# A change to a kernel

A Trainium2 kernel in raw Bass. Each change is traced through the code before it is run; then its result is given, and at the end why.

## The inputs

From the reference program:

~~~python
D_MODEL = 1024
BATCH = 1
SEQ = 512
DEPTH = 1
HEAD_DIM = 128
MIX_WIDTH = D_MODEL
GDN_WIDTH = MIX_WIDTH // 2
RET_WIDTH = MIX_WIDTH - GDN_WIDTH
GDN_HEADS = GDN_WIDTH // HEAD_DIM
RET_HEADS = RET_WIDTH // HEAD_DIM
SHORT_CONV = 4
FFN_CONV = 3
D_FF = ((8 * D_MODEL // 3 + 255) // 256) * 256
CHUNK = 64
RET_ROPE_BASE = 10000.0
EPS = 1e-6
IN_SPLITS = (GDN_WIDTH, GDN_WIDTH, GDN_WIDTH, GDN_WIDTH, GDN_HEADS, GDN_HEADS,
             RET_WIDTH, RET_WIDTH, RET_WIDTH, RET_WIDTH)
IN_COLS = 4 * GDN_WIDTH + 2 * GDN_HEADS + 4 * RET_WIDTH
DEPTH_2 = 2
HEAD_DIM_2 = 64
Q_HEADS = 8
KV_HEADS = 2
GROUP = Q_HEADS // KV_HEADS
ATTN_WIDTH = Q_HEADS * HEAD_DIM_2
KV_WIDTH = KV_HEADS * HEAD_DIM_2
WINDOW = 128
BLOCK = 128
POOL_WIDTH = D_MODEL - ATTN_WIDTH
POOL_WINDOWS = (2, 4, 8, 16)
POOL_GROUPS = len(POOL_WINDOWS)
POOL_GC = POOL_WIDTH // POOL_GROUPS
EVEN_IN = ATTN_WIDTH + 2 * KV_WIDTH + ATTN_WIDTH + POOL_WIDTH + POOL_WIDTH
CONV_WIDTH = D_MODEL
CONV_K = 31
def setup_inputs(seed=0):
    out = dict(first_inputs(seed))
    for name, value in second_inputs(seed + 1).items():
        if name != "x":
            out[name + "_2"] = value
    return out
def setup_inputs(seed=0):
    import zlib
    import numpy as np
    out = dict(_drawn_inputs(seed))
    spreads = {}
    factors = {'gdn_norm_w': 4.504, 'mlp_norm_w': 2.939, 'a_sinks_2': 3.802, 'c_ln_b_2': 4.766}
    for name, (base, spread) in spreads.items():
        noise = np.random.default_rng([zlib.crc32(name.encode()), seed]).standard_normal(out[name].shape)
        drawn = base * np.exp(spread * noise) if base else spread * noise
        out[name] = __import__('jax').numpy.asarray(drawn.astype(out[name].dtype))
    for name, factor in factors.items():
        out[name] = (out[name] * factor).astype(out[name].dtype)
    return out
~~~

## The kernel

This version passes the check below. Parts that the changes do not touch are left out, as marked.

~~~python
import math
from contextlib import ExitStack
import numpy as np
import concourse.bass as bass
from concourse import mybir
P = 128
S = 512
D = 1024
KT = D // P
NB = S // P
H = 4
GW = H * P
# ... lines 13 to 17 left out
LN_EXP_SET = 6
# ... lines 19 to 23 left out
CK = 31
# ... lines 25 to 30 left out
MUL, ADD, SUB = ALU.mult, ALU.add, ALU.subtract
# ... lines 32 to 36 left out
    VEC_AT[_name] = _n
    _n += _rows
# ... lines 39 to 55 stand in the diff
        if 0 <= n - 2 * q < 8:
            return q + (n - 2 * q) % 4, (n - 2 * q) // 4
    return n // 2, n % 2
def halves_when_done(u):
    for q in QUADS:
        if 0 <= u - q < 4:
            return 2 * q + 5 + u - q
    for q in WIDE:
        if 0 <= u - q < 4:
            return 2 * q + 8
    return 2 * u + 2
def wide(u):
# ... lines 68 to 73 stand in the diff
    n = 0
    for q in range(p % 2, p + 1, 2):
        n += 3 if U6 <= 2 * q < U7 else 2
    return n
def build(nc, a, const, out, x_t):
    ctx = ExitStack()
    with ctx:
        base = (nc.sbuf_base + 31) // 32 * 32
        def at(name, shape, dt, off):
            return nc.alloc_sbuf_tensor_at(name, shape, dt, offset=base + off)
        def sem(name):
            return ctx.enter_context(nc.semaphore(name))
        RAW = at("raw", [P, 2, KT, 256], F32, 0)
        WH = at("w_hi", [P, 4, 4, P], F32R, 16384)
        WL = at("w_lo", [P, 4, 4, P], F32R, 24576)
        XA = at("x_a", [P, KT, 2, S], F32R, 32768)
        AR = 65536
        G = 204800
        IDENT = at("ident", [P, P], F32, G)
        ONES = at("ones", [P, P], F32, G + 512)
        RSTD = at("rstd", [P, S], F32, G + 1024)
        ACC = at("acc", [P, S], F32, G + 3072)
# ... lines 96 to 98 left out
        DCW = at("dw_conv", [P, CK, KT], F32, G + 6208)
        RCOL = at("rstd_col", [P, NB], F32, G + 7200)
        CB = at("const_bias", [P, 4], F32, G + 7232)
# ... lines 102 to 143 left out
        BETA = SM[:, 3, :]
# ... lines 145 to 152 left out
        RES = at("res", [P, KT, S], F32, AR)
        XB = at("x_b", [P, KT, 2, S], F32R, AR + 16384)
# ... lines 155 to 164 left out
        A3 = AR + 49152
# ... lines 166 to 178 left out
        AS = at("att_small", [P, 8, 8], F32, A3 + 82368)
        SINK = at("sink", [P, QH], F32, A3 + 82624)
# ... lines 181 to 191 stand in the diff
        YTOK = at("y_by_token", [P, NB, D], F32, A3 + 57344)
# ... lines 193 to 200 stand in the diff
        bank_free = sem("bank_free")
        op_src, op_hi, op_lo = sem("op_src"), sem("op_hi"), sem("op_lo")
        sq_ready, acc_done = sem("sq_ready"), sem("acc_done")
        sqw_ready, accw_done = sem("weighted_sq_ready"), sem("weighted_acc_done")
        pre0_mean, pre0_rstd = sem("pre0_mean_ready"), sem("pre0_rstd_ready")
        stat_filled, rstd_ready = sem("stat_filled"), sem("rstd_ready")
        dchain, achain, gchain = sem("dve_step"), sem("act_step"), sem("pool_step")
# ... lines 208 to 211 left out
        par_filled, par_ready = sem("par_filled"), sem("par_ready")
        ones_ready = sem("ones_ready")
        conv_ready, silu_done = sem("gdn_conv_ready"), sem("gdn_silu_done")
# ... lines 215 to 237 left out
        gate_done = sem("gate_silu")
# ... lines 239 to 241 left out
        pt_filled, pt_ready = sem("pt_filled"), sem("pt_ready")
        ov_filled, ov_taken = sem("att_o_filled"), sem("att_o_taken")
# ... lines 244 to 257 stand in the diff
        yinv_ready, yhalf_scaled = sem("y_1_over_rms"), sem("y_half_scaled")
        out0_ready = sem("out_half0_ready")
        rest_filled, rest_taken, ot_ready = sem("x_t_filled"), sem("x_t_taken"), sem("out_ready")
        block = ctx.enter_context(nc.Block())
        def f32(ap):
            return ap.bitcast(F32)
        def vec(name, k=0):
            c = VEC_AT[name] + k
            return VEC[:, c:c + 1]
        @block.sync
        def _(sp):
# ... lines 269 to 427 left out
        def _(gp):
# ... lines 429 to 432 left out
            def unit(u):
                split_lo(2 * u)
                split_lo(2 * u + 1)
# ... lines 436 to 440 left out
            def add_squares(st, k0, k1, squares):
                if k0 == 0 and st > 0:
                    gp.wait_ge(rstd_ready, st)
                for k in range(k0, k1):
                    gp.wait_ge(sq_ready, squares_before(st) + k + 1)
                    if k == 0:
                        nc.gpsimd.tensor_copy(ACC[:, :], squares[:, 0, :]).then_inc(acc_done, 1)
                    else:
                        gp.wait_ge(acc_done, squares_before(st) + k)
                        nc.gpsimd.tensor_tensor(ACC[:, :], ACC[:, :], squares[:, k % 2, :], ADD) \
                            .then_inc(acc_done, 1)
# ... lines 452 to 459 left out
            gp.wait_ge(c2_in, 96)
            nc.gpsimd.tensor_tensor(LB[:, :, :], LOWER.unsqueeze(1).broadcast_to([P, 16, P]),
                                    BETA.unsqueeze(2).broadcast_to([P, 16, P]), MUL).then_inc(lb_ready, 1)
# ... lines 463 to 465 left out
            gp.wait_ge(dexp, 1)
            nc.gpsimd.tensor_tensor(T[:, :, :], T[:, :, :], UPPER.unsqueeze(1).broadcast_to([P, 16, P]),
                                    MUL).then_inc(dt_ready, 1)
            for u in range(17, U3):
                unit(u)
# ... lines 471 to 522 stand in the diff
                nc.gpsimd.tensor_tensor(YTOK[:, b, 0:512], YTOK[:, b, 0:512], REST[:, b, 0:512], ADD) \
                    .then_inc(out0_ready, 1)
        @block.scalar
        def _(act):
            steps = [0]
            def table(n):
                nc.scalar.add_instruction(mybir.InstLoadActFuncSet(
                    name=nc.get_next_instruction_name(), act_func_set_id=n,
                    engine=mybir.EngineType.Activation, ins=[], outs=[]))
            def step(ins):
                steps[0] += 1
                ins.then_inc(achain, 1)
                act.wait_ge(achain, steps[0])
            def split_hi(n, i=None):
# ... lines 537 to 547 left out
            def splits(u):
                if u not in QUADS and u - 1 not in QUADS:
                    split_hi(2 * u + 3)
                if u not in QUADS and u + 1 not in QUADS:
                    split_hi(2 * u + 4)
            def operand_hi(src, dst, scale):
                nc.scalar.activation(dst, src, ACT.Copy, scale=scale).then_inc(op_hi, 1)
            def square(st, k, src, dst):
                if k >= 2:
                    act.wait_ge(acc_done, squares_before(st) + k - 1)
                nc.scalar.activation(dst, src, ACT.Square).then_inc(sq_ready, 1)
            def stat(st):
                table(LN_EXP_SET)
                act.wait_ge(stat_filled, st + 1)
                step(nc.scalar.activation(RSTD[:, :], PS[:, 7, :], ACT.Ln, bias=CB[:, 0:1], scale=1.0 / D))
                nc.scalar.activation(RSTD[:, :], RSTD[:, :], ACT.Exp, scale=-0.5).then_inc(rstd_ready, 1)
# ... lines 564 to 792 left out
            for u in range(U5, U6):
# ... lines 794 to 817 left out
                if j == 9:
                    act.wait_ge(py_filled, 1)
                    for g in range(4):
                        nc.scalar.activation(PL[:, g, :], MX[:, g, :], ACT.Copy,
                                             scale=vec("pool_scale", g)).then_inc(py_taken, 1)
# ... lines 823 to 828 left out
                if j >= 9:
                    g = j - 9
                    act.wait_ge(bank_free, M5 + 14 + g + 1)
                    nc.scalar.activation(GB[:, g, :], GB[:, g, :], ACT.Silu).then_inc(gate_done, 1)
            split_hi(2 * U6 + 2)
            split_hi(2 * U6 + 3)
            act.wait_ge(bank_free, M5 + 18)
            nc.scalar.activation(GB[:, 3, :], GB[:, 3, :], ACT.Silu).then_inc(gate_done, 1)
            for g in range(4):
                act.wait_ge(op_src, 28 + g + 1)
                operand_hi(MIXF[:, 4 + g, :], XB[:, 4 + g, 0, :], 1.0)
            split_hi(2 * U6 + 4)
            split_hi(2 * U6 + 5)
# ... lines 842 to 911 stand in the diff
                                     PS[:, REST_BANK[k % 4], :].rearrange("p (b f) -> p b f", b=NB),
                                     ACT.Copy).then_inc(rest_taken, 1)
            def square_by_token(g, b):
                if b < NB - 1:
                    act.wait_ge(y_done, 3 * g + b + 1)
                else:
                    act.wait_ge(half_done, 2 * U8 + 8 * (g + 1))
# ... lines 919 to 922 left out
            def deviation(b):
                act.wait_ge(yss_ready, b + 1)
                nc.scalar.activation(AS[:, 2, b:b + 1], AS[:, 1, b:b + 1], ACT.Sqrt, bias=CB[:, 0:1],
                                     scale=1.0 / D).then_inc(ysd_ready, 1)
            def scale_first_half(b):
                act.wait_ge(yinv_ready, b + 1)
                nc.scalar.activation(YTOK[:, b, 0:512], YTOK[:, b, 0:512], ACT.Copy,
                                     scale=AS[:, 3, b:b + 1]).then_inc(yhalf_scaled, 1)
# ... lines 931 to 948 left out
        def _(dve):
# ... lines 950 to 952 left out
            def step(ins):
                steps[0] += 1
                ins.then_inc(dchain, 1)
                dve.wait_ge(dchain, steps[0] if late[0] is None else late[0] + steps[0])
            def tile_done(u):
                dve.wait_ge(half_done, halves_when_done(u))
            def operand_lo(f, src, dst_lo, dst_hi, scale=1.0):
                dve.wait_ge(op_hi, f + 1)
                v.scalar_tensor_tensor(out=dst_lo, in0=src, scalar=scale, in1=f32(dst_hi), op0=MUL, op1=SUB) \
                    .then_inc(op_lo, 1)
            def accumulate(st, k, sq):
                n = squares_before(st) + k
                dve.wait_ge(sq_ready, n + 1)
                if k == 0:
                    v.tensor_copy(ACC[:, :], sq).then_inc(acc_done, 1)
                else:
                    dve.wait_ge(acc_done, n)
                    v.tensor_tensor(ACC[:, :], ACC[:, :], sq, ADD).then_inc(acc_done, 1)
# ... lines 971 to 1271 left out
            for u in range(U5, U6):
# ... lines 1273 to 1286 left out
                if n == 16:
                    dve.wait_ge(ov_taken, 8)
                    dve.wait_ge(gate_done, 3)
                    for t in range(4):
                        v.tensor_tensor(MIXF[:, t, :], MIXF[:, t, :], GA[:, t, :], MUL).then_inc(op_src, 1)
                    for t in range(4):
                        operand_lo(32 + t, MIXF[:, t, :], XB[:, t, 1, :], XB[:, t, 0, :])
            dve.wait_ge(py_taken, 4)
            for g in range(5):
                if g < 4:
                    dve.wait_ge(gate_done, 4 + g)
                    v.tensor_tensor(MIXF[:, 4 + g, :], PL[:, g, :], GB[:, g, :], MUL).then_inc(op_src, 1)
                if g >= 1:
                    operand_lo(36 + g - 1, MIXF[:, 3 + g, :], XB[:, 3 + g, 1, :], XB[:, 3 + g, 0, :])
# ... lines 1301 to 1399 stand in the diff
                v.tensor_tensor(YTOK[:, b, g * 512:(g + 1) * 512], PS[:, (M8 + b) % 4, :],
                                WPOST[:, g * 512:(g + 1) * 512], MUL).then_inc(bank_free, 1)
# ... lines 1402 to 1422 left out
        def _(pe):
            mm, tr = nc.tensor.matmul, nc.tensor.transpose
            def operand(f):
                pe.wait_ge(op_hi, f + 1)
                pe.wait_ge(op_lo, f + 1)
            def three(out, w_hi_, w_lo_, x_hi_, x_lo_, first, last):
                mm(out, w_hi_, x_hi_, start=first, stop=False)
                mm(out, w_hi_, x_lo_, start=False, stop=False)
                return mm(out, w_lo_, x_hi_, start=False, stop=last)
            def half_unit(n, out, X, k0, kn, first, last, fill=None, later=None):
# ... lines 1433 to 1440 left out
                ins.then_inc(half_done, 1)
            def deltanet_ssq():
                pe.wait_ge(tokk_ready, 4)
                pe.wait_ge(tokv_ready, 16)
                pe.wait_ge(o_ready, 4)
# ... lines 1446 to 1455 stand in the diff
                                half_unit(2 * q + j, PS[:, (m + j) % 4, :], X, 0, 4, True, False,
                                          fill if j == 0 else None)
# ... lines 1458 to 1464 left out
                if m >= 4:
                    pe.wait_ge(bank_free, m - 3 if mlater is None else mlater + (m - 3))
# ... lines 1467 to 1469 left out
            def wide_half(n, X, fill=None, last_of=None):
# ... lines 1471 to 1478 left out
                for b in range(NB):
                    if k == 0:
                        pe.wait_ge(bank_free, m + b - 3)
                    xh, xl = (X[:, k, q, b * P:(b + 1) * P] for q in range(2))
                    ins = three(PS[:, (m + b) % 4, :], xh, xl, w, wl, k == 0, k == KT - 1)
                    if k == KT - 1 and b < NB - 1 and last_of is not None:
                        ins.then_inc(last_of, 1)
# ... lines 1486 to 1491 stand in the diff
                pe.wait_ge(accw_done, KT)
                mm(PS[:, 6, :], ONES[:, :], ACCW[:, :], start=True, stop=True).then_inc(stat_filled, 1)
            def rstd_columns(n):
                pe.wait_ge(rstd_ready, n)
# ... lines 1496 to 1771 left out
            for u in range(U5, U6):
# ... lines 1773 to 1789 left out
                if j == 9:
# ... lines 1791 to 1793 left out
                    for g in range(4):
                        ins = mm(PS[:, 4 + g, :], PW[:, g, :], PL[:, g, :], start=True, stop=True)
                    ins.then_inc(py_filled, 1)
# ... lines 1797 to 1840 stand in the diff
                for b in range(NB):
                    ins = tr(PS[:, REST_BANK[k % 4], b * P:(b + 1) * P], RES[:, k, b * P:(b + 1) * P],
                             IDENT[:, :])
                ins.then_inc(rest_filled, 1)
            pe.wait_ge(off_ready, 1)
            for k in range(3):
                x_by_token(k)
            pe.wait_ge(var_ready, 1)
# ... lines 1849 to 1903 left out
~~~

## The check

Each version is built for the chip and then run in the instruction-level simulator with its race detector on. The run must end, and the outputs must be finite and agree with the reference within bounds. A version can fail by a data race, a semaphore race, a deadlock, NaN or inf, wrong values, a read of memory that it has not written, or a refusal by the build. The simulator fills memory that was never written with NaN and refuses most reads of bytes that still belong to an earlier tile.

## Change 1, to the kernel above

~~~diff
--- before.py
+++ after.py
@@ -39,17 +39,21 @@
 NVEC = _n
 U1, U2, U3, U4, U5, U6, U7, U8 = 0, 32, 40, 84, 108, 126, 134, 158
 UNITS = 166
-M1, M2, M3, M4, M5, M6, M7, M8 = 0, 32, 40, 84, 92, 110, 118, 142
+M1, M2, M3, M4, M5, M6, M7, M8 = 0, 32, 40, 84, 92, 110, 118, 143
 PAIRS = UNITS // 2
 FILL = {1: 0, 2: 1, 3: 2, 5: 3, 6: 4, 7: 5, 8: 6}
-PE_TAPS = [4, 5, 5, 6, 6, 6, 7, 7]
+TAP_PHASES = 4
+TAP_STEPS = 8
+HEAD = TAP_PHASES * (TAP_STEPS - 1)
+GPW = S + HEAD
+CONV_AFTER = {2 * k + 4: k for k in range(KT)}
+SHIFT_AFTER = 8
+SQUARES_AT = {11: (0, 1), 13: (2, 3), 15: (4,), 17: (5,), 19: (6, 7)}
+SUMS_AFTER = 20
 REST_BANK = [4, 5, 7, 6]
 RET_GAP = [19, 20, 23, 24]
 QUADS = (U1, U2, U6, U7)
-SPLIT_AT = [3, 5, 7]
-SUM_AT = [U7 + n for n in (13, 15, 18, 21, 22, 23)]
 POOL_SQUARES = 5
-SHIFTED_BY_DVE = 3
 WIDE = (12, U8, U8 + 4)
 def unit_half(n):
     for q in QUADS:
@@ -68,6 +72,8 @@
     return any(0 <= u - q < 4 for q in WIDE)
 def split_when_free(p):
     return 4 * p - 2 if 2 * (p - 2) in QUADS else 4 * (p - 1)
+def m7(n):
+    return M7 + n + (1 if n > SHIFT_AFTER else 0)
 def squares_before(st):
     return 8 * (st if st < 3 else st - 1)
 def loads_before(p):
@@ -181,11 +187,17 @@
         SQ3 = at("sq3", [P, 2, S], F32, A3 + 82656)
         Y = at("y", [P, KT, S], F32, A3 + 57344)
         YT = at("y_t", [P, 2, S], F32, A3 + 75776)
-        GPW = S + CK - 1
-        GLU = at("glu", [P, KT, GPW], F32, A3)
+        GLU = at("glu", [P, 2, S], F32, A3)
+        GH = at("glu_hi", [P, 2, GPW], F32R, A3 + 4096)
+        GL = at("glu_lo", [P, 2, GPW], F32R, A3 + 8416)
+        DCWH = at("tap_hi", [P, 32, KT], F32R, A3 + 12736)
+        DCWL = at("tap_lo", [P, 32, KT], F32R, A3 + 13760)
+        EYE32 = at("eye32", [P, 32], F32, A3 + 14784)
         CV = at("conv", [P, KT, S], F32, A3 + 17344)
+        SQ5 = at("sq5", [P, KT, S], F32, A3 + 17344)
+        LSQ = at("ln_sq", [P, 2, S], F32, A3 + 33728)
         GT3 = at("gate3", [P, KT, S], F32, A3 + 57344)
-        DG = at("tap_diag", [P, sum(PE_TAPS), P], F32, AR + 16384)
+        TW = at("tap_w", [P, 4, 2, TAP_STEPS, P], F32R, AR + 16384)
         ABUF = at("a_buf", [P, 4, S], F32, A3 + 41920)
         CT = at("c_t", [P, 2, S], F32, A3 + 50112)
         REST = at("x_by_token", [P, NB, D], F32, A3)
@@ -193,8 +205,11 @@
         WPOST = at("post_w", [P, D], F32, A3 + 75776)
         PS = ctx.enter_context(nc.psum_tensor("ps", [P, 8, S], F32))
         MX = PS[:, 4:8, :]
-        MEAN = ABUF[:, 0, :]
-        OFF = ABUF[:, 3, :]
+        MEAN = CT[:, 0, :]
+        OFF = CT[:, 1, :]
+        DSUM = SQ3[:, 0, :]
+        SSUM = SQ3[:, 1, :]
+        RLN = LSQ[:, 0, :]
         raw_in = [sem("raw_in0"), sem("raw_in1")]
         w_hi, w_lo = sem("w_hi_ready"), sem("w_lo_ready")
         half_done = sem("half_done")
@@ -244,14 +259,15 @@
         pool_ready, py_filled, py_taken = sem("pooled_ready"), sem("pool_y_filled"), sem("pool_y_taken")
         ff_prod, ff_hi, ff_lo = sem("ff_product"), sem("ff_hi"), sem("ff_lo")
         sig_done = sem("sigmoid_done")
-        diag_ready, glu_ready = sem("tap_diag_ready"), sem("glu_ready")
-        cv_filled, cv_ready = sem("conv_part_filled"), sem("conv_ready")
-        mean_ready, off_ready, var_ready = sem("mean_ready"), sem("mean_off_ready"), sem("var_ready")
-        centered, centered_last, shifted = sem("ln_centered"), sem("ln_centered_last"), sem("ln_shifted")
-        cv_added = sem("conv_added")
-        ln_added, scaled = sem("ln_square_added"), sem("layer7_scaled")
+        tap_rounded, tap_parts = sem("tap_hi_ready"), sem("tap_parts_ready")
+        tapw_ready, glu_ready = sem("tap_weights_ready"), sem("glu_ready")
+        g_hi, g_lo = sem("glu_hi_ready"), sem("glu_lo_ready")
+        cv_filled, cv_copied, cv_ready = sem("conv_filled"), sem("conv_phase_copied"), sem("conv_ready")
+        shift_sum, shift_filled = sem("shift_sum_ready"), sem("shift_filled")
+        off_ready, var_ready = sem("mean_off_ready"), sem("var_ready")
+        centered, lsq_ready, lsq_added = sem("ln_centered"), sem("ln_square_ready"), sem("ln_square_added")
+        acc5_ready, dsum_ready, lnsum_filled = sem("pre1_squares_added"), sem("ln_dsum_ready"), sem("ln_sums_filled")
         ln_in, ln_done = sem("ln_in"), sem("ln_silu")
-        cm_filled = sem("mean_filled")
         vt_filled, vt_ready = sem("att_v_filled"), sem("att_v_ready")
         wpost_in, y_done, ysq_done = sem("post_w_in"), sem("y_block_done"), sem("y_squared")
         yss_ready, ysd_ready = sem("y_sum_ready"), sem("y_deviation_ready")
@@ -471,52 +487,39 @@
             with gp.Fori(0, 11) as i:
                 for j in range(8):
                     split_lo(2 * U3 + j, i * 8)
-            def scale(n):
-                if n == 0:
-                    gp.wait_ge(rstd_ready, 6)
-                gp.wait_ge(bank_free, M7 + n + 1)
-                t = ABUF[:, n % 4, :] if n < 16 else GT3[:, n - 16, :]
-                nc.gpsimd.tensor_tensor(t, t, RSTD[:, :], MUL).then_inc(scaled, 1)
+            def tap_parts_made():
+                gp.wait_ge(op_hi, 40)
+                nc.gpsimd.memset(f32(GH[:, :, 0:HEAD]), 0.0).then_inc(tap_parts, 1)
+                nc.gpsimd.memset(f32(GL[:, :, 0:HEAD]), 0.0).then_inc(tap_parts, 1)
+                nc.gpsimd.memset(f32(DCWH[:, 0, :]), 0.0).then_inc(tap_parts, 1)
+                nc.gpsimd.memset(f32(DCWL[:, 0, :]), 0.0).then_inc(tap_parts, 1)
+                nc.gpsimd.tensor_copy(EYE32[:, :], IDENT[:, 0:32]).then_inc(tap_parts, 1)
+                for r in range(1, 4):
+                    gp.wait_ge(tap_parts, 4 + r)
+                    nc.gpsimd.tensor_tensor(EYE32[:, :], EYE32[:, :], IDENT[:, 32 * r:32 * r + 32], ADD) \
+                        .then_inc(tap_parts, 1)
+                gp.wait_ge(tap_rounded, 1)
+                nc.gpsimd.tensor_tensor(DCWL[:, 1:32, :], DCW[:, :, :], f32(DCWH[:, 1:32, :]), SUB) \
+                    .then_inc(tap_parts, 1)
+                gp.wait_ge(tap_parts, 9)
+            def tap_weights(k):
+                if k == 0:
+                    gp.wait_ge(half_done, 2 * U7)
+                if k >= 4:
+                    gp.wait_ge(cv_filled, k - 3)
+                for part, taps in enumerate((DCWH, DCWL)):
+                    nc.gpsimd.tensor_tensor(TW[:, k % 4, part, :, :].rearrange("p j (q c) -> p (j q) c", c=32),
+                                            EYE32[:, :].unsqueeze(1).broadcast_to([P, 32, 32]),
+                                            f32(taps[:, :, k]).unsqueeze(2).broadcast_to([P, 32, 32]), MUL) \
+                        .then_inc(tapw_ready, 1)
+            tap_weights_at = {U7 + 1: 0, U7 + 2: 1, U7 + 4: 2, U7 + 5: 3, U7 + 7: 4, U7 + 9: 5, U7 + 11: 6, U7 + 13: 7}
             for u in range(U4, UNITS):
-                if u == U7 + 1:
-                    add_squares(5, 0, SPLIT_AT[0], SQ3)
                 split_lo(2 * u)
-                if u == U7 + 1:
-                    add_squares(5, SPLIT_AT[0], POOL_SQUARES, SQ3)
-                if u == U8 + 1:
-                    gp.wait_ge(mean_ready, 1)
-                    for k in range(KT - 1):
-                        nc.gpsimd.tensor_tensor(CV[:, k, :], CV[:, k, :], MEAN, SUB).then_inc(centered, 1)
-                n = u - 2 - U7
-                if 1 <= n < 24:
-                    scale(n)
                 split_lo(2 * u + 1)
-                if n == 0:
-                    scale(n)
-                if u in SUM_AT:
-                    k = 1 + SUM_AT.index(u)
-                    gp.wait_ge(cv_ready, k + 1)
-                    if k >= 2:
-                        gp.wait_ge(cv_added, k - 1)
-                    nc.gpsimd.tensor_tensor(ACC[:, :], CV[:, 0, :] if k == 1 else ACC[:, :], CV[:, k, :], ADD) \
-                        .then_inc(cv_added, 1)
-                if u == U8 + 1:
-                    gp.wait_ge(off_ready, 1)
-                    gp.wait_ge(centered, KT - 1)
-                    gp.wait_ge(centered_last, 1)
-                    gp.wait_ge(ln_added, KT)
-                    for k in range(SHIFTED_BY_DVE, KT):
-                        nc.gpsimd.tensor_tensor(CV[:, k, :], CV[:, k, :], OFF, SUB).then_inc(shifted, 1)
-                k = u - U7 - 2
-                if 0 <= k < KT:
-                    if k == 0:
-                        gp.wait_ge(half_done, 2 * U7)
-                        gp.wait_ge(par_ready, 4)
-                    n0, n1 = sum(PE_TAPS[:k]), sum(PE_TAPS[:k + 1])
-                    nc.gpsimd.tensor_tensor(DG[:, n0:n1, :],
-                                            IDENT[:, :].unsqueeze(1).broadcast_to([P, n1 - n0, P]),
-                                            DCW[:, CK - (n1 - n0):CK, k].unsqueeze(2)
-                                            .broadcast_to([P, n1 - n0, P]), MUL).then_inc(diag_ready, 1)
+                if u == U6 + 3:
+                    tap_parts_made()
+                if u in tap_weights_at:
+                    tap_weights(tap_weights_at[u])
             gp.wait_ge(rest_taken, KT)
             for b in range(NB - 1):
                 gp.wait_ge(yhalf_scaled, b + 1)
@@ -842,70 +845,85 @@
             for u in range(U6, U7):
                 splits(u)
                 k = u - U6
+                if k == 1:
+                    nc.scalar.activation(DCWH[:, 1:32, :], DCW[:, :, :], ACT.Copy).then_inc(tap_rounded, 1)
                 if k >= 1:
                     act.wait_ge(bank_free, M6 + k)
                     square(4, k - 1, Y[:, k - 1, :], SQ3[:, (k - 1) % 2, :])
-            act.wait_ge(bank_free, M6 + KT)
-            square(4, KT - 1, Y[:, KT - 1, :], SQ3[:, 1, :])
+            act.wait_ge(half_done, 2 * U7)
+            square(4, KT - 1, PS[:, (M6 + KT - 1) % 4, :], SQ3[:, 1, :])
+            split_hi(2 * U7 + 2)
+            split_hi(2 * U7 + 3)
             stat(4)
             for k in range(KT):
-                if k in SPLIT_AT:
-                    split_hi(2 * U7 + 2 + SPLIT_AT.index(k))
+                if k in (4, 5):
+                    split_hi(2 * U7 + k)
                 act.wait_ge(op_src, 32 + k + 1)
                 operand_hi(RES[:, k, :], XA[:, k, 0, :], vec("pre1", k))
-                square(5, k, RES[:, k, :], SQ3[:, k % 2, :])
-            split_hi(2 * U7 + 5)
-            stat(5)
-            def activate(n):
-                if n < 16 and n % 2 == 0:
-                    return
-                act.wait_ge(scaled, n + 1)
-                if n < 16:
-                    t = ABUF[:, n % 4, :]
-                    nc.scalar.activation(t, t, ACT.Sigmoid).then_inc(sig_done, 1)
-                else:
-                    nc.scalar.activation(GT3[:, n - 16, :], GT3[:, n - 16, :], ACT.Silu).then_inc(gate_done, 1)
-            for u in range(U7, U8):
-                splits(u)
-                n = u - U7
-                if n == 23:
-                    act.wait_ge(glu_ready, KT)
-                    act.wait_ge(cm_filled, 1)
-                    nc.scalar.activation(MEAN, PS[:, 7, :], ACT.Copy, scale=1.0 / (P * (KT - 1))) \
-                        .then_inc(mean_ready, 1)
-                if n >= 1:
-                    activate(n - 1)
-                if 4 <= n < 16:
-                    act.wait_ge(glu_ready, n // 2 - 1)
-                act.wait_ge(half_done, halves_when_done(u))
-                nc.scalar.activation(ABUF[:, n % 4, :] if n < 16 else GT3[:, n - 16, :],
-                                     PS[:, (M7 + n) % 4, :], ACT.Copy).then_inc(bank_free, 1)
+                nc.scalar.activation(SQ5[:, k, :], RES[:, k, :], ACT.Square).then_inc(sq_ready, 1)
+            def gated(k):
+                act.wait_ge(bank_free, m7(2 * k + 1) + 1)
+                b = ABUF[:, (2 * k + 1) % 4, :]
+                nc.scalar.activation(b, b, ACT.Sigmoid).then_inc(sig_done, 1)
+                act.wait_ge(glu_ready, k + 1)
+                act.wait_ge(tap_parts, 9)
+                if k >= 2:
+                    act.wait_ge(cv_filled, k - 1)
+                nc.scalar.activation(GH[:, k % 2, HEAD:], GLU[:, k % 2, :], ACT.Copy).then_inc(g_hi, 1)
+            def gate_silu(n):
+                act.wait_ge(bank_free, m7(n) + 1)
+                nc.scalar.activation(GT3[:, n - 16, :], GT3[:, n - 16, :], ACT.Silu).then_inc(gate_done, 1)
+            def last_phase(k):
+                act.wait_ge(cv_filled, k + 1)
+                for r in range(4):
+                    nc.scalar.activation(CV[32 * r:32 * r + 32, k, :], PS[96:128, 4 + r, :], ACT.Copy) \
+                        .then_inc(cv_copied, 1)
+            def ln_square(k):
+                act.wait_ge(centered, k + 1)
+                if k >= 2:
+                    act.wait_ge(lsq_added, max(1, k - 2))
+                nc.scalar.activation(LSQ[:, k % 2, :], CV[:, k, :], ACT.Square).then_inc(lsq_ready, 1)
+            def ln_tile(k):
+                act.wait_ge(ln_in, k + 1)
+                nc.scalar.activation(CV[:, k, :], CV[:, k, :], ACT.Silu, bias=vec("ln_b", k)).then_inc(ln_done, 1)
+            def ln_operand(k):
+                act.wait_ge(op_src, 40 + k + 1)
+                operand_hi(CV[:, k, :], XB[:, k, 0, :], 1.0)
+            for n in range(24):
+                u = U7 + n
+                if u - 1 != U7 and u != U7:
+                    split_hi(2 * u + 3)
+                if n == 3:
+                    stat(5)
+                    gated(0)
+                if n >= 4:
+                    if n - 1 < 16 and n % 2 == 0:
+                        gated(n // 2 - 1)
+                    if n - 1 >= 16:
+                        gate_silu(n - 1)
+                if u != U7:
+                    split_hi(2 * u + 4)
+                if n in CONV_AFTER:
+                    last_phase(CONV_AFTER[n])
+                for k in SQUARES_AT.get(n, ()):
+                    ln_square(k)
+                if n == 21:
+                    table(LN_EXP_SET)
+                    act.wait_ge(var_ready, 1)
+                    step(nc.scalar.activation(RLN, ACC[:, :], ACT.Ln, bias=CB[:, 0:1]))
+                    nc.scalar.activation(RLN, RLN, ACT.Exp, scale=-0.5).then_inc(rstd_ready, 1)
+                    ln_tile(0)
+                if n >= 22:
+                    ln_tile(n - 21)
+                    ln_operand(n - 22)
             split_hi(2 * U8 + 3)
-            for k in range(KT):
-                if k < KT - 1:
-                    act.wait_ge(centered, k + 1)
-                else:
-                    act.wait_ge(centered_last, 1)
-                if k >= 2:
-                    act.wait_ge(ln_added, k - 1)
-                nc.scalar.activation(ABUF[:, 1 + k % 2, :], CV[:, k, :], ACT.Square).then_inc(sq_ready, 1)
-            table(LN_EXP_SET)
-            act.wait_ge(scaled, 24)
-            act.wait_ge(var_ready, 1)
-            step(nc.scalar.activation(RSTD[:, :], ACC[:, :], ACT.Ln, bias=CB[:, 0:1]))
-            nc.scalar.activation(RSTD[:, :], RSTD[:, :], ACT.Exp, scale=-0.5).then_inc(rstd_ready, 1)
-            for k in range(KT + 1):
+            for k in range(3, KT + 1):
                 if k < KT:
-                    act.wait_ge(ln_in, k + 1)
-                    nc.scalar.activation(CV[:, k, :], CV[:, k, :], ACT.Silu, bias=vec("ln_b", k)) \
-                        .then_inc(ln_done, 1)
-                if k >= 1:
-                    act.wait_ge(op_src, 40 + k)
-                    operand_hi(CV[:, k - 1, :], XB[:, k - 1, 0, :], 1.0)
-                if k == 2:
-                    activate(23)
-                if k >= 3:
-                    split_hi(2 * U8 + k + 1)
+                    ln_tile(k)
+                ln_operand(k - 1)
+                if k == 3:
+                    gate_silu(23)
+                split_hi(2 * U8 + k + 1)
             def x_by_token(k):
                 act.wait_ge(rest_filled, k + 1)
                 nc.scalar.activation(REST[:, :, k * P:(k + 1) * P],
@@ -1301,99 +1319,169 @@
             def post(st, name, f, yt):
                 dve.wait_ge(rstd_ready, st + 1)
                 first = steps[0]
-                for k in range(KT + 2):
-                    if k < KT:
-                        v.scalar_tensor_tensor(out=yt[:, k % 2, :], in0=Y[:, k, :], scalar=vec(name, k),
-                                               in1=RSTD[:, :], op0=MUL, op1=MUL).then_inc(dchain, 1)
-                        steps[0] += 1
-                    if 1 <= k <= KT:
-                        dve.wait_ge(dchain, first + k)
-                        v.tensor_tensor(RES[:, k - 1, :], RES[:, k - 1, :], yt[:, (k - 1) % 2, :], ADD) \
-                            .then_inc(op_src, 1)
-                    if k >= 1 and k < KT:
-                        dve.wait_ge(op_src, 32 + k)
+                def scaled_tile(k):
                     if k >= 2:
-                        q = k - 2
-                        dve.wait_ge(op_src, 32 + q + 1)
-                        operand_lo(f + q, RES[:, q, :], XA[:, q, 1, :], XA[:, q, 0, :], vec("pre1", q))
-                        if q >= POOL_SQUARES:
-                            accumulate(5, q, SQ3[:, q % 2, :])
+                        dve.wait_ge(op_src, 32 + k - 1)
+                    v.scalar_tensor_tensor(out=yt[:, k % 2, :], in0=Y[:, k, :], scalar=vec(name, k),
+                                           in1=RSTD[:, :], op0=MUL, op1=MUL).then_inc(dchain, 1)
+                    steps[0] += 1
+                scaled_tile(0)
+                for k in range(KT):
+                    dve.wait_ge(dchain, first + k + 1)
+                    v.tensor_tensor(RES[:, k, :], RES[:, k, :], yt[:, k % 2, :], ADD).then_inc(op_src, 1)
+                    if k < KT - 1:
+                        scaled_tile(k + 1)
+                    dve.wait_ge(op_src, 32 + k + 1)
+                    operand_lo(f + k, RES[:, k, :], XA[:, k, 1, :], XA[:, k, 0, :], vec("pre1", k))
             for k in range(KT):
                 tile_done(U6 + k)
+                if k == KT - 1:
+                    accumulate(4, k - 1, SQ3[:, (k - 1) % 2, :])
+                    dve.wait_ge(sq_ready, squares_before(5))
                 v.tensor_copy(Y[:, k, :], PS[:, (M6 + k) % 4, :]).then_inc(bank_free, 1)
-                if k >= 1:
+                if 1 <= k < KT - 1:
                     accumulate(4, k - 1, SQ3[:, (k - 1) % 2, :])
-            accumulate(4, KT - 1, SQ3[:, (KT - 1) % 2, :])
             post(4, "post0", 40, YT)
-            step(v.memset(GLU[:, :, 0:CK - 1], 0.0))
-            tap_at = [0]
-            todo = [(k, i) for k in range(KT) for i in range(CK - PE_TAPS[k] + 2)]
-            last_of_chain = [0, 0]
-            def taps(n, tiles):
-                for _ in range(n):
-                    if tap_at[0] == len(todo) or todo[tap_at[0]][0] >= tiles:
-                        return
-                    k, i = todo[tap_at[0]]
-                    tap_at[0] += 1
-                    own = CK - PE_TAPS[k]
-                    chain = 1 if i == own else i % 2
-                    d = (CV[:, k, :], CT[:, k % 2, :])[chain]
-                    if i <= own + 1 and (i > 1 or k > 0):
-                        dve.wait_ge(dchain, last_of_chain[chain] if i <= own else max(last_of_chain))
-                    if i == own + 1:
-                        v.tensor_tensor(CV[:, k, :], CV[:, k, :], CT[:, k % 2, :], ADD).then_inc(cv_ready, 1)
-                        continue
-                    if i == own:
-                        dve.wait_ge(cv_filled, k + 1)
-                        ins = v.tensor_tensor(d, d, PS[:, 4 + k % 3, :], ADD)
-                    elif i == 0:
-                        ins = v.tensor_scalar(d, GLU[:, k, i:i + S], DCW[:, i, k:k + 1], vec("dw_b", k), MUL, ADD)
-                    elif i == 1:
-                        ins = v.tensor_scalar(d, GLU[:, k, i:i + S], DCW[:, i, k:k + 1], None, MUL)
-                    else:
-                        ins = v.scalar_tensor_tensor(out=d, in0=GLU[:, k, i:i + S], scalar=DCW[:, i, k:k + 1],
-                                                     in1=d, op0=MUL, op1=ADD)
-                    steps[0] += 1
-                    ins.then_inc(dchain, 1)
-                    last_of_chain[chain] = steps[0]
-            for k in range(KT):
-                dve.wait_ge(scaled, 2 * k + 2)
+            dve.wait_ge(sq_ready, squares_before(5) + 2)
+            step(v.tensor_tensor(ACC[:, :], SQ5[:, 0, :], SQ5[:, 1, :], ADD))
+            for k in range(2, KT):
+                dve.wait_ge(sq_ready, squares_before(5) + k + 1)
+                ins = v.tensor_tensor(ACC[:, :], ACC[:, :], SQ5[:, k, :], ADD)
+                if k < KT - 1:
+                    step(ins)
+                else:
+                    ins.then_inc(acc5_ready, 1)
+            dve.wait_ge(rstd_ready, 6)
+            def evict(n):
+                tile_done(U7 + n)
+                t = ABUF[:, n % 4, :] if n < 16 else GT3[:, n - 16, :]
+                v.tensor_tensor(t, PS[:, m7(n) % 4, :], RSTD[:, :], MUL).then_inc(bank_free, 1)
+            def glu(k):
+                dve.wait_ge(bank_free, m7(2 * k) + 1)
                 dve.wait_ge(sig_done, k + 1)
-                v.tensor_tensor(GLU[:, k, CK - 1:], ABUF[:, 2 * k % 4, :], ABUF[:, (2 * k + 1) % 4, :], MUL) \
+                if k >= 2:
+                    dve.wait_ge(g_hi, k - 1)
+                    dve.wait_ge(g_lo, k - 1)
+                v.tensor_tensor(GLU[:, k % 2, :], ABUF[:, 2 * k % 4, :], ABUF[:, (2 * k + 1) % 4, :], MUL) \
                     .then_inc(glu_ready, 1)
                 dve.wait_ge(glu_ready, k + 1)
-                taps(19, k + 1)
-            taps(CK * KT, KT)
-            dve.wait_ge(cv_ready, KT)
-            dve.wait_ge(mean_ready, 1)
-            v.tensor_tensor(CV[:, KT - 1, :], CV[:, KT - 1, :], MEAN, SUB).then_inc(centered_last, 1)
-            dve.wait_ge(cm_filled, 2)
-            v.tensor_scalar(OFF, PS[:, 7, :], 1.0 / D, None, MUL).then_inc(off_ready, 1)
-            dve.wait_ge(off_ready, 1)
-            step(v.tensor_tensor(ACC[:, :], OFF, OFF, MUL))
-            dve.wait_ge(ln_added, KT)
-            step(v.scalar_tensor_tensor(out=ACC[:, :], in0=PS[:, 6, :], scalar=1.0 / D, in1=ACC[:, :],
-                                        op0=MUL, op1=SUB))
-            v.tensor_scalar(ACC[:, :], ACC[:, :], 0.0, None, ALU.max).then_inc(var_ready, 1)
-            dve.wait_ge(centered, KT - 1)
-            for k in range(SHIFTED_BY_DVE):
+                dve.wait_ge(g_hi, k + 1)
+                dve.wait_ge(tap_parts, 9)
+                if k >= 2:
+                    dve.wait_ge(cv_filled, k - 1)
+                v.tensor_tensor(GL[:, k % 2, HEAD:], GLU[:, k % 2, :], f32(GH[:, k % 2, HEAD:]), SUB) \
+                    .then_inc(g_lo, 1)
+            def add_phases(k):
+                first = steps[0]
+                for q in (2, 1, 0):
+                    late_by = TAP_PHASES - 1 - q
+                    for r in range(4):
+                        if q == 2:
+                            dve.wait_ge(cv_copied, 4 * k + r + 1)
+                        else:
+                            dve.wait_ge(dchain, steps[0] - 3)
+                        y = CV[32 * r:32 * r + 32, k, late_by:S]
+                        ins = v.tensor_tensor(y, PS[32 * q:32 * q + 32, 4 + r, 0:S - late_by], y, ADD)
+                        if q == 0 and r == 3:
+                            ins.then_inc(cv_ready, 1)
+                        else:
+                            ins.then_inc(dchain, 1)
+                            steps[0] += 1
+            def center(k):
+                dve.wait_ge(dchain, steps[0])
+                dve.wait_ge(cv_ready, k + 1)
+                v.scalar_tensor_tensor(out=CV[:, k, :], in0=CV[:, k, :], scalar=vec("dw_b", k), in1=MEAN,
+                                       op0=ADD, op1=SUB).then_inc(centered, 1)
+            def add_centered(k):
+                dve.wait_ge(centered, k + 1)
+                ins = v.tensor_tensor(DSUM, CV[:, 0, :] if k == 1 else DSUM, CV[:, k, :], ADD)
+                if k < KT - 1:
+                    step(ins)
+                else:
+                    ins.then_inc(dsum_ready, 1)
+            def add_ln_square(k):
+                dve.wait_ge(lsq_ready, k + 1)
+                if k >= 2:
+                    dve.wait_ge(lsq_added, k - 1)
+                v.tensor_tensor(SSUM, LSQ[:, 0, :] if k == 1 else SSUM, LSQ[:, k % 2, :], ADD).then_inc(lsq_added, 1)
+            def ln_statistics():
+                dve.wait_ge(lnsum_filled, 2)
+                v.tensor_scalar(OFF, PS[:, 7, :], 1.0 / D, None, MUL).then_inc(off_ready, 1)
+                dve.wait_ge(off_ready, 1)
+                step(v.tensor_tensor(ACC[:, :], OFF, OFF, MUL))
+                step(v.scalar_tensor_tensor(out=ACC[:, :], in0=PS[:, 6, :], scalar=1.0 / D, in1=ACC[:, :],
+                                            op0=MUL, op1=SUB))
+                v.tensor_scalar(ACC[:, :], ACC[:, :], 0.0, None, ALU.max).then_inc(var_ready, 1)
+            def shift(k):
                 step(v.tensor_tensor(CV[:, k, :], CV[:, k, :], OFF, SUB))
-            dve.wait_ge(rstd_ready, 7)
-            dve.wait_ge(gate_done, 7 + KT - 1)
-            for k in range(KT + 2):
+            def ln_scaled(k):
+                dve.wait_ge(rstd_ready, 7)
+                v.scalar_tensor_tensor(out=CV[:, k, :], in0=CV[:, k, :], scalar=vec("ln_g", k),
+                                       in1=RLN, op0=MUL, op1=MUL).then_inc(ln_in, 1)
+            def ln_gated(k):
+                dve.wait_ge(ln_done, k + 1)
+                dve.wait_ge(gate_done, 7 + k + 1)
+                v.tensor_tensor(CV[:, k, :], CV[:, k, :], GT3[:, k, :], MUL).then_inc(op_src, 1)
+            def ln_low(k):
+                dve.wait_ge(op_src, 40 + k + 1)
+                operand_lo(48 + k, CV[:, k, :], XB[:, k, 1, :], XB[:, k, 0, :])
+            for n in range(24):
+                evict(n)
+                if n < 16 and n % 2 == 1:
+                    glu(n // 2)
+                if n in CONV_AFTER:
+                    k = CONV_AFTER[n]
+                    add_phases(k)
+                    if k == 0:
+                        dve.wait_ge(cv_ready, 1)
+                        step(v.tensor_scalar(ACC[:, :], CV[:, 0, :], vec("dw_b", 0), None, ADD))
+                    elif k == 1:
+                        dve.wait_ge(cv_ready, 2)
+                        v.scalar_tensor_tensor(out=ACC[:, :], in0=CV[:, 1, :], scalar=vec("dw_b", 1),
+                                               in1=ACC[:, :], op0=ADD, op1=ADD).then_inc(shift_sum, 1)
+                    elif k == 2:
+                        dve.wait_ge(shift_filled, 1)
+                        v.tensor_scalar(MEAN, PS[:, (M7 + SHIFT_AFTER + 1) % 4, :], 1.0 / (2 * P), None, MUL) \
+                            .then_inc(bank_free, 1)
+                        dve.wait_ge(bank_free, M7 + SHIFT_AFTER + 2)
+                        for c in range(3):
+                            center(c)
+                        add_centered(1)
+                        add_centered(2)
+                    else:
+                        center(k)
+                        if k == 3:
+                            add_ln_square(1)
+                        elif k == 4:
+                            add_ln_square(2)
+                            add_ln_square(3)
+                        else:
+                            add_ln_square(k - 1)
+                        add_centered(k)
+                        if k == KT - 1:
+                            add_ln_square(k)
+                if n == SUMS_AFTER:
+                    ln_statistics()
+                    shift(0)
+                    shift(1)
+                    ln_scaled(0)
+                if n == SUMS_AFTER + 1:
+                    shift(2)
+                    ln_scaled(1)
+                    ln_gated(0)
+                if n == SUMS_AFTER + 2:
+                    shift(3)
+                    ln_scaled(2)
+                    ln_gated(1)
+                    ln_low(0)
+            for k in range(3, KT + 2):
+                if k + 1 < KT:
+                    shift(k + 1)
                 if k < KT:
-                    if k >= SHIFTED_BY_DVE:
-                        dve.wait_ge(shifted, k + 1 - SHIFTED_BY_DVE)
-                    v.scalar_tensor_tensor(out=CV[:, k, :], in0=CV[:, k, :], scalar=vec("ln_g", k),
-                                           in1=RSTD[:, :], op0=MUL, op1=MUL).then_inc(ln_in, 1)
-                if 1 <= k <= KT:
-                    if k == KT:
-                        dve.wait_ge(gate_done, 7 + KT)
-                    dve.wait_ge(ln_done, k)
-                    v.tensor_tensor(CV[:, k - 1, :], CV[:, k - 1, :], GT3[:, k - 1, :], MUL) \
-                        .then_inc(op_src, 1)
-                if k >= 2:
-                    operand_lo(48 + k - 2, CV[:, k - 2, :], XB[:, k - 2, 1, :], XB[:, k - 2, 0, :])
+                    ln_scaled(k)
+                if k <= KT:
+                    ln_gated(k - 1)
+                ln_low(k - 2)
             dve.wait_ge(wpost_in, 16)
             def weighted(g, b):
                 dve.wait_ge(ysq_done, 4 * g + b + 1)
@@ -1446,10 +1534,29 @@
                 for h in range(H):
                     pe.wait_ge(rsq_ready, 1 + h + 1)
                     mm(PS[:, 4 + h, :], ONES[:, :], RR[:, h, :], start=True, stop=True).then_inc(rssq_filled, 1)
+            def first_halves(m, X, fill):
+                for k in range(2):
+                    operand(8 * fill + k)
+                    for j in range(4):
+                        if k == 0:
+                            pe.wait_ge(bank_free, m + j - 3)
+                            pe.wait_ge(w_hi, 2 * U7 + j + 1)
+                            pe.wait_ge(w_lo, 2 * U7 + j + 1)
+                        three(PS[:, (m + j) % 4, :], WH[:, j, k, :], WL[:, j, k, :],
+                              X[:, k, 0, :], X[:, k, 1, :], k == 0, False)
+                for j in range(4):
+                    for k in range(2, 4):
+                        if j == 0:
+                            operand(8 * fill + k)
+                        ins = three(PS[:, (m + j) % 4, :], WH[:, j, k, :], WL[:, j, k, :],
+                                    X[:, k, 0, :], X[:, k, 1, :], False, False)
+                    ins.then_inc(half_done, 1)
             def unit(u, m, X, fill=None, later=None, mlater=None, midway=None):
                 for q in QUADS:
                     if 0 <= u - q < 4:
-                        if u == q:
+                        if u == q and u == U7:
+                            first_halves(m, X, fill)
+                        elif u == q:
                             for j in range(4):
                                 if m >= 4:
                                     pe.wait_ge(bank_free, m + j - 3)
@@ -1486,6 +1593,14 @@
                 ins.then_inc(half_done, 1)
             def stat(st):
                 pe.wait_ge(acc_done, squares_before(st) + 8)
+                mm(PS[:, 7, :], ONES[:, :], ACC[:, :], start=True, stop=True).then_inc(stat_filled, 1)
+            def attention_stat():
+                pe.wait_ge(acc_done, squares_before(4) + 7)
+                mm(PS[:, 7, :], ONES[:, :], ACC[:, :], start=True, stop=False)
+                pe.wait_ge(sq_ready, squares_before(5))
+                mm(PS[:, 7, :], ONES[:, :], SQ3[:, 1, :], start=False, stop=True).then_inc(stat_filled, 1)
+            def pre1_stat():
+                pe.wait_ge(acc5_ready, 1)
                 mm(PS[:, 7, :], ONES[:, :], ACC[:, :], start=True, stop=True).then_inc(stat_filled, 1)
             def final_stats():
                 stat(2)
@@ -1797,44 +1912,44 @@
             for k in range(KT):
                 unit(U6 + k, M6 + k, XB, fill=4 if k == 0 else None)
             pe.wait_ge(py_taken, 4)
-            stat(4)
+            attention_stat()
             def conv_part(k):
-                pe.wait_ge(glu_ready, k + 1)
-                pe.wait_ge(diag_ready, k + 1)
-                if k >= 3:
-                    pe.wait_ge(cv_ready, k - 2)
+                pe.wait_ge(g_hi, k + 1)
+                pe.wait_ge(g_lo, k + 1)
+                pe.wait_ge(tapw_ready, 2 * k + 2)
+                if k >= 1:
+                    pe.wait_ge(cv_ready, k)
                 else:
-                    pe.wait_ge(py_taken, 4)
-                n = PE_TAPS[k]
-                for t in range(n):
-                    i = CK - n + t
-                    ins = mm(PS[:, 4 + k % 3, :], DG[:, sum(PE_TAPS[:k]) + t, :], GLU[:, k, i:i + S],
-                             start=(t == 0), stop=(t == n - 1))
+                    pe.wait_ge(rstd_ready, 6)
+                for j in range(TAP_STEPS):
+                    for part, g in ((0, GH), (0, GL), (1, GH)):
+                        for r in range(4):
+                            p = slice(32 * r, 32 * r + 32)
+                            first, last = j == 0 and part == 0 and g is GH, j == TAP_STEPS - 1 and part == 1
+                            ins = mm(PS[:, 4 + r, :], TW[p, k % 4, part, j, :],
+                                     g[p, k % 2, TAP_PHASES * j:TAP_PHASES * j + S], start=first, stop=last)
                 ins.then_inc(cv_filled, 1)
-            def channel_sum(last):
-                if last:
-                    pe.wait_ge(centered_last, 1)
-                    pe.wait_ge(mean_ready, 1)
-                else:
-                    pe.wait_ge(cv_added, KT - 2)
-                    pe.wait_ge(rstd_ready, 6)
-                mm(PS[:, 7, :], ONES[:, :], CV[:, KT - 1, :] if last else ACC[:, :], start=True, stop=True) \
-                    .then_inc(cm_filled, 1)
-            conv_after = {2 * k + 4: k for k in range(KT)}
+            def shift_mean():
+                pe.wait_ge(bank_free, M7 + SHIFT_AFTER + 1 - 3)
+                pe.wait_ge(shift_sum, 1)
+                mm(PS[:, (M7 + SHIFT_AFTER + 1) % 4, :], ONES[:, :], ACC[:, :], start=True, stop=True) \
+                    .then_inc(shift_filled, 1)
+            def ln_sums():
+                pe.wait_ge(cv_ready, KT)
+                pe.wait_ge(dsum_ready, 1)
+                mm(PS[:, 7, :], ONES[:, :], DSUM, start=True, stop=True).then_inc(lnsum_filled, 1)
+                pe.wait_ge(lsq_added, KT - 1)
+                mm(PS[:, 6, :], ONES[:, :], SSUM, start=True, stop=True).then_inc(lnsum_filled, 1)
             for n in range(24):
-                unit(U7 + n, M7 + n, XA, fill=5 if n == 0 else None, midway=5)
-                if n in conv_after:
-                    conv_part(conv_after[n])
-                if n == 22:
-                    channel_sum(False)
-            for k in range(KT):
-                if k == KT - 2:
-                    channel_sum(True)
-                if k == 0:
-                    pe.wait_ge(cv_ready, 6)
-                pe.wait_ge(sq_ready, squares_before(6) + k + 1)
-                mm(PS[:, 6, :], ONES[:, :], ABUF[:, 1 + k % 2, :], start=(k == 0), stop=(k == KT - 1)) \
-                    .then_inc(ln_added, 1)
+                unit(U7 + n, m7(n), XA, fill=5 if n == 0 else None)
+                if n == 2:
+                    pre1_stat()
+                if n in CONV_AFTER:
+                    conv_part(CONV_AFTER[n])
+                if n == SHIFT_AFTER:
+                    shift_mean()
+                if n == SUMS_AFTER:
+                    ln_sums()
             def x_by_token(k):
                 if k >= 4:
                     pe.wait_ge(rest_taken, k - 3)
~~~

### Trace

1. Hunks in order.
 - Constants: M8 142→143, new tap, shift and schedule constants, `m7(n)`.
 - Memory: GLU is two slots. GH, GL, DCWH, DCWL, EYE32, SQ5, LSQ and TW are new. MEAN and OFF move to CT, DSUM and SSUM to SQ3, RLN to LSQ.
 - Semaphores: renamed set.
 - Pool: tap parts and TW; scaling, sums, centring and DG go.
 - Scalar: square 7 from PSUM, SQ5, `gated`, `last_phase`, LN work inside the 24 trips.
 - Vector: `evict`, `glu`, `add_phases`, centring, statistics.
 - Tensor: `first_halves`, two statistics, a convolution in 32-row tiles on banks 4–7, `shift_mean`, `ln_sums`.

2. Space from A3. GPW = 512+28 = 540. GH runs 4096–8416, GL to 12736, DCWH to 13760, DCWL to 14784, EYE32 to 14912, below CV at 17344. CV and SQ5 end at 33728, LSQ at 37824, below ABUF at 41920. CT ends at 54208, below GT3. TW is 4·2·8·128·4 = 32768 bytes, from AR+16384 up to A3, over XB. No unintended overlap inside the printed set.

3. Does TW hit XB while it is read? `gp.wait_ge(half_done, 2 * U7)` puts it after the last XB unit. The later XB writes in `ln_operand` follow `var_ready`, which follows `cv_ready` 8, so every TW read is over.

4. Convolution algebra. EYE32 sums four identity slices, so TW[p, j, 32q+c] is tap index 4j+q where p%32 = c. Bank 4+r, row 32q+c, column t holds sum over j of w[4j+q]·x[t+4j−28]. Delaying phase q by 3−q gives x[t+4j+q−31]. Index 0 is the zeroed tap, so real tap i uses x[t+i−30], a causal 31-tap filter. Phase 3 is copied whole; phases 2, 1, 0 are added from column 1, 2, 3. Values agree.

5. Operand rules. Row tiles start at 0/32/64/96 in both operands, and each row tile has its own bank 4+r, as the Trainium skill's PSUM page asks of different row tiles. `add_phases` has one PSUM and one SBUF input, so the skill's Vector hang clause, which needs two SBUF tensor inputs in different quadrants, does not apply. Gpsimd touches only SBUF.

6. `add_phases` self-order. With base f, q=1 row r waits f+4+r−3 = f+r+1, which is q=2 row r. q=0 row r waits f+8+r−3 = f+5+r, which is q=1 row r. The last add raises only `cv_ready`. For k=0 the ACC read waits `cv_ready` 1 without naming rows 0–2 of q=0; those precede row 3 in the Vector's strict FIFO, and the skill describes a held-up pipe per instruction rather than reordering. Signalling a group by its last instruction also carries `py_filled`. `center` additionally waits `dchain`.

7. Do Scalar and Vector collide on banks 4–7? Vector at q=2 row r waits `cv_copied` 4k+r+1, so the Scalar has left that bank. Tensor's `conv_part(k)` waits `cv_ready` k, closing the reuse. For k=0, `rstd_ready` 6 means bank 7 was read after `pre1_stat`.

8. Bank ring. Slots for n=0..8 are M7+0..8, shift M7+9, n=9 M7+10, n=23 M7+24; total 118+25 = 143 = M8. The Vector frees in that order: evict(8) raises 127, MEAN raises 128, evict(9) raises 129. `shift_mean` waits M7+6, which frees slot M7+5 of the same bank.

9. Square 7. Scalar waits `half_done` 2·U7 and reads bank 1 (117%4); Vector waits `sq_ready` 32 before copying that bank. `acc_done` ends at 24+7 = 31, as `attention_stat` asks, and SQ3[1] is added by its second matmul. SQ3[1] is overwritten by square 7 after `acc_done` 30, meaning square 5 was read. SQ5 counts run 33 to 40; `stat_filled` reaches 5 then 6.

10. Weight splits. Before: 2·U7+1 ends the U6 loop. Then +2, +3, then +4, +5 at k=4, 5, then n=1 gives +6, n=2 gives +7, +8, and n=23 gives +49, +50 = 2·U8+2; then +3 and 4..9. Each half appears once. At k=4, +4 reuses the slot of half 2·U7, finished by `first_halves` using operands 0–3, already issued. `first_halves` slot j equals 252%4+j.

11. Deadlock around the front: `gated(0)` needs evict(1), which needs `rstd_ready` 6, hence `pre1_stat` after unit 2. Scalar issues splits up to +9 before `stat(5)`; units 0–3 need no freed bank beyond the old ones. `glu(0)` and `gated(0)` alternate sigmoid, product, high, low without a cycle.

12. Middle: Vector at n=10 waits `lsq_ready` 2, which Scalar gives at n=11, after split +26. That slot needs the first half of unit 11, whose bank M7+12 needs `bank_free` M7+9, raised at evict(8). `conv_part(3)` needs glu(3) from n=7 and `cv_ready` 3 from n=8. No circle. At n=18 Vector waits for squares 6 and 7 at Scalar n=19, needing evict(18), already issued, and split +42, needing unit 19 and evict(15). Closed.

13. Pool: `tap_weights(4)` at U7+7 waits `cv_filled` 1 after unit 4; its preceding split +15 already needs unit 5 done. Its consumer comes after unit 12. k=7 at U7+13 waits conv 3, used after unit 18. No stall.

14. LSQ: ln_square(2) waits one addition, the one that read both slots; ln_square(7) waits 5, which freed slot 1. RLN overwrites LSQ[0] after seven additions through `var_ready`.

15. Tail: Scalar n=21 waits `var_ready`; Vector n=20 gives it after `ln_sums`, then waits `rstd_ready` 7 for ln_scaled(0). n=22: ln_gated(1) gets ln_tile(1), whose `ln_in` 2 came at n=21. `op_hi` 49 serves ln_low(0); `op_src` 41 serves ln_operand(0). k=3..9 finishes tiles 3..7, and gate 23 is activated at k=3.

16. DCW: the `par_ready` 4 wait on Pool is gone. Pool now follows `tap_rounded` from Scalar, which reads DCW first. Scalar's earlier parameter wait is in lines left out, as are the Vector's; Scalar reads DCW much later than startup.

17. Early writes: Scalar writes DCWH at U6+1 and Pool writes GH after `op_hi` 40. Older occupants there (the gates GA among them) have omitted addresses. Both writes follow `op_src` 32, so the gate products are finished; only the low-part reads of MIXF could still run. The printed lines show no overlap.

18. Statistics: MEAN divides by 256 for two tiles; OFF is the mean of the centred values; variance subtracts OFF². Biases enter CV once, in `center`. REST overlays the tap area only after `off_ready`.

19. No fault is established. The riskiest new access is the reuse of GH and the convolution banks, closed by `cv_filled` k−1 and `cv_ready` k. The residual risk is the unseen occupancy at U6 in step 17. The forecast is a pass.

Verdict before the run: it passes the check (chance of passing: 77 in 100).

### Result

The version passed the check. It also gave the right result on a Trainium2 chip.

## Why change 1 passed

A near version deadlocked:

~~~text
DeadlockException: Deadlock detected!
simulate(): machine quiescent with 22 timeline(s) still parked — deadlock:
  core 0 I-1029: parked on SemWait { wait: SyncWait { sync_type: semaphore, id: 102, ant_name: Some("w_hi_ready"), wait_mode: sem_ge_imm, wait_value: Some(313), wait_reg: None }, receive_overhead_ns: 35 }
  core 0 I-2470: parked on SemWait { wait: SyncWait { sync_type: semaphore, id: 105, ant_name: Some("bank_free"), wait_mode: sem_ge_imm, wait_value: Some(139), wait_reg: None }, receive_overhead_ns: 8 }
[cut]
~~~

From that version to this one:

~~~diff
--- before.py
+++ after.py
@@ -49,5 +49,5 @@
 CONV_AFTER = {2 * k + 4: k for k in range(KT)}
 SHIFT_AFTER = 8
-SQUARES_AT = {11: (0, 1), 13: (2, 3), 15: (4,), 17: (5,), 19: (6,), 20: (7,)}
+SQUARES_AT = {11: (0, 1), 13: (2, 3), 15: (4,), 17: (5,), 19: (6, 7)}
 SUMS_AFTER = 20
 REST_BANK = [4, 5, 7, 6]
~~~

The easiest break was the loop between Scalar and Vector at the end of the layer-norm squares. In trip 18 Vector runs `add_ln_square(6)`, `add_centered(7)` and `add_ln_square(7)`. The last waits `lsq_ready` 8, so `ln_square(7)` must come before anything on Scalar that needs `evict(19)`. The entry `19: (6, 7)` does this. In trip 19 Scalar has only passed `gate_silu(18)`, which needs `evict(18)`, and Vector has issued that already.

The near version had `19: (6,), 20: (7,)`. In trip 20 Scalar runs `gate_silu(n - 1)`, here `gate_silu(19)`, before the squares. It waits `bank_free` for m7(19)+1 = 118+19+1+1 = 139, the value in the message. `evict(19)` follows `add_ln_square(7)` on Vector, which waits for the square behind that gate. Neither moves.

The other parked wait, `w_hi_ready` 313, is half 312, the first half of unit U7+22. `split_hi(2 * u + 4)` for u = 154 is that half and stands after the blocked gate. The message names no engine. Tensor is held earlier than either wait: after unit U7+20, `ln_sums` waits `lsq_added` 7, which only `add_ln_square(7)` raises. So the wait for 139 is Scalar's `gate_silu(19)`, and I-1029 is probably Pool in `split_lo(312)`, whose body is left out.

The rule comes from the code: each engine's stream meets its waits in written order.

The trace in hindsight. The forecast was right. Step 12 decided it: "squares 6 and 7 at Scalar n=19, needing evict(18), already issued" is the order whose loss stopped the near version. Step 10 has a wrong number: "252%4+j"; `first_halves` uses halves from `2 * U7` = 268, and 252 is 2·U6. Both leave remainder 0, so the slots agree.

Steps 16 and 17 rested on left-out lines: parameter waits and older occupants at U6. Step 6 left rows 0–2 of the first tile to issue order. The simulator run reported no race on either point; the chip run shows only a right result.

To carry over. When work is moved between trips of two engines' loops, compare for each awaited item the trip where it is produced with the waits standing before it on the producer, and check that none needs a step the consumer issues after its own wait.
